# A change to a kernel

A Trainium2 kernel in Tile. Each change is traced through the code before it is run; then its result is given, and at the end why.

## The inputs

From the reference program:

~~~python
D_MODEL = 1024
BATCH = 1
SEQ = 256
DEPTH = 2
GRID_W = 64
CTX_LEN = 256
HEAD_DIM = 64
ROPE_THETA = 10000.0
A_HEADS = 6
A_KV_HEADS = 2
B_CH = 256
CONV_W = 31
C_HEADS = 6
C_KV_HEADS = 2
WINDOW = 128
BLOCK = 128
A_Q = A_HEADS * HEAD_DIM
A_KV = A_KV_HEADS * HEAD_DIM
C_Q = C_HEADS * HEAD_DIM
C_KV = C_KV_HEADS * HEAD_DIM
D_MIX = A_Q + B_CH + C_Q
D_IN = A_Q + 2 * A_KV + 2 * B_CH + C_Q + 2 * C_KV
N_GROUPS = 4
EXPERTS_PER_GROUP = 8
N_EXPERTS = N_GROUPS * EXPERTS_PER_GROUP
TOP_K = 2
D_EXPERT = 512
MOE_CHUNK = 256
N_MOD = 6
EPS = 1e-6
ATTN_SCALE = HEAD_DIM ** -0.5
kernel_name = "hymba_diffusion_hybrid_hmoe"
_drawn_inputs = setup_inputs
def setup_inputs(seed: int = 0) -> dict:
    key = jax.random.key(seed)
    ks = jax.random.split(key, 32)
    f32 = jnp.float32
    def nrm(k, shape, scale):
        return jax.random.normal(k, shape, f32) * scale
    D = D_MODEL
    return {
        "x": nrm(ks[0], (BATCH, SEQ, D), 1.0),
        "c": nrm(ks[1], (BATCH, D), 1.0),
        "ctx": nrm(ks[2], (BATCH, CTX_LEN, D), 1.0),
        "c_ctx": nrm(ks[3], (D,), 1.0),
        "norm1_g": 1.0 + nrm(ks[4], (DEPTH, D), 0.05),
        "norm2_g": 1.0 + nrm(ks[5], (DEPTH, D), 0.05),
        "w_mod": nrm(ks[6], (DEPTH, D, N_MOD * D), 0.5 * D ** -0.5),
        "b_mod": nrm(ks[7], (DEPTH, N_MOD * D), 0.02),
        "w_in": nrm(ks[8], (DEPTH, D, D_IN), D ** -0.5),
        "q_norm_g": 1.0 + nrm(ks[9], (DEPTH, HEAD_DIM), 0.05),
        "k_norm_g": 1.0 + nrm(ks[10], (DEPTH, HEAD_DIM), 0.05),
        "conv_w": nrm(ks[11], (DEPTH, CONV_W, 1, B_CH), CONV_W ** -0.5),
        "conv_b": nrm(ks[12], (DEPTH, B_CH), 0.02),
        "conv_ln_g": 1.0 + nrm(ks[13], (DEPTH, B_CH), 0.05),
        "conv_ln_b": nrm(ks[14], (DEPTH, B_CH), 0.02),
        "sink": nrm(ks[15], (DEPTH, C_HEADS), 0.5),
        "w_out": nrm(ks[16], (DEPTH, D_MIX, D), D_MIX ** -0.5),
        "w_group": nrm(ks[17], (DEPTH, D, N_GROUPS), D ** -0.5),
        "b_group": nrm(ks[18], (DEPTH, N_GROUPS), 0.01),
        "w_expert": nrm(ks[19], (DEPTH, D, N_EXPERTS), D ** -0.5),
        "b_expert": nrm(ks[20], (DEPTH, N_EXPERTS), 0.01),
        "w_gate": nrm(ks[21], (DEPTH, N_EXPERTS, D, D_EXPERT), D ** -0.5),
        "w_up": nrm(ks[22], (DEPTH, N_EXPERTS, D, D_EXPERT), D ** -0.5),
        "w_down": nrm(ks[23], (DEPTH, N_EXPERTS, D_EXPERT, D), D_EXPERT ** -0.5),
        "final_g": 1.0 + nrm(ks[24], (D,), 0.05),
    }
def setup_inputs(seed=0):
    import zlib
    import numpy as np
    out = dict(_drawn_inputs(seed))
    spreads = {}
    factors = {'norm1_g': 4.501,
     'q_norm_g': 8.0,
     'k_norm_g': 8.0,
     'conv_b': 7.155,
     'conv_ln_g': 4.529,
     'conv_ln_b': 8.0,
     'sink': 8.0,
     'b_group': 5.672,
     'b_expert': 5.447}
    for name, (base, spread) in spreads.items():
        noise = np.random.default_rng([zlib.crc32(name.encode()), seed]).standard_normal(out[name].shape)
        drawn = base * np.exp(spread * noise) if base else spread * noise
        out[name] = __import__('jax').numpy.asarray(drawn.astype(out[name].dtype))
    for name, factor in factors.items():
        out[name] = (out[name] * factor).astype(out[name].dtype)
    return out
~~~

## The kernel

This version passes the check below. Parts that the changes do not touch are left out, as marked.

~~~python
from contextlib import ExitStack
import numpy as np
import concourse.bass as bass
import concourse.tile as tile
from concourse import mybir
from concourse.bass import ds
from concourse._compat import with_exitstack
F32 = mybir.dt.float32
F32R = mybir.dt.float32r
BF = mybir.dt.bfloat16
I32 = mybir.dt.int32
AF = mybir.ActivationFunctionType
OP = mybir.AluOpType
# ... lines 14 to 16 left out
D = 1024
KC = D // 128
SEQ = 256
DEPTH = 2
# ... lines 21 to 30 left out
def trunk(ctx: ExitStack, tc: tile.TileContext, t_in, rope, out, cfg):
    nc = tc.nc
    pe, ve, sc, gp, sp = nc.tensor, nc.vector, nc.scalar, nc.gpsimd, nc.sync
    (x_d, c_d, ctx_d, cctx_d, n1_d, n2_d, wmod_d, bmod_d, win_d, qg_d, kg_d, cw_d, cb_d, lg_d, lb_d,
     sink_d, wout_d, wgrp_d, bgrp_d, wexp_d, bexp_d, wgate_d, wup_d, wdown_d, fg_d) = t_in
    ring = ctx.enter_context(tc.tile_pool(name="ring", bufs=1))
    per = ctx.enter_context(tc.tile_pool(name="per", bufs=1))
    sm = ctx.enter_context(tc.tile_pool(name="sm", bufs=2))
    rt = ctx.enter_context(tc.tile_pool(name="rt", bufs=1))
# ... lines 40 to 42 left out
    ps1 = ctx.enter_context(tc.tile_pool(name="ps1", bufs=4, space=PSUM))
    ctx.enter_context(tc.manual_schedule(engines={ET.SP}))
    def K4(name, shape=(128, 1024), dt=F32):
        return k4.tile(list(shape), dt, tag="k4", name=name)
# ... lines 47 to 55 left out
    def P2(name, dt=F32):
        return ps2.tile([128, 2, 512], dt, tag="p2", name=name)
    def P1(name, dt=F32):
        return ps1.tile([128, 512], dt, tag="p1", name=name)
    turn = [0]
    def slot(name):
        turn[0] += 1
        return ring.tile([128, 2048], F32, tag=f"ring{turn[0] % cfg['ring']}", name=name)
# ... lines 64 to 98 left out
    gp.iota(jp, pattern=[[1, 128]], base=0, channel_multiplier=-1)
    ident = per.tile([128, 128], F32, name="ident")
    ve.tensor_scalar(ident, jp, 0.0, None, op0=OP.is_equal)
    identr = per.tile([128, 128], F32R, name="identr")
    ve.tensor_copy(identr, ident)
    identb = per.tile([128, 128], BF, name="identb")
    ve.tensor_copy(identb, ident)
    tri = per.tile([128, 128], BF, name="tri")
    ve.tensor_scalar(tri, jp, 0.0, None, op0=OP.is_gt)
# ... lines 108 to 113 left out
    masks = per.tile([128, 2, 128], BF, name="masks")
# ... lines 115 to 117 left out
    gp.iota(i64i, pattern=[[1, 64]], base=1, channel_multiplier=0)
# ... lines 119 to 136 left out
    gp.iota(i16i, pattern=[[1, 16]], base=0, channel_multiplier=0)
# ... lines 138 to 157 left out
    for r, src in ((0, cb_d), (4, lg_d), (8, lb_d)):
# ... lines 159 to 164 left out
        gp.dma_start(t, bass.AP(tensor=src.tensor, offset=src.offset, ap=[[0, 128], [1, n]]))
# ... lines 166 to 177 left out
        sc.activation(sm.tile([128, 1], F32, name="warm"), after[:, 0:1], AF.Sqrt, scale=0.0)
# ... lines 179 to 190 left out
    xT = per.tile([128, KC, 512], F32, name="xT")
    ssq0 = per.tile([128, 4], F32, name="ssq0")
    for i in range(4):
        scr = K4("sqs")
        sc.activation(scr, xtok[i], AF.Square, accum_out=ssq0[:, i:i + 1])
# ... lines 196 to 198 left out
        dst = xT[:, :, 128 * i:128 * i + 128]
        src = pt.rearrange("p a (b f) -> p (a b) f", f=128)
# ... lines 201 to 216 left out
    def mod_load(l, m, c0, nc, load=load_k):
        f = 128 * nc
        nr = (1024 if load is load_k4 else 2048) // f * 128
        ws = [load(wmod_d[l][nr * a:nr * a + nr, 1024 * m + 128 * c0:1024 * m + 128 * c0 + f], "wm") for a in range(D // nr)]
# ... lines 221 to 273 left out
        ve.tensor_tensor(u, r, r, op=OP.mult)
        ve.scalar_tensor_tensor(u, u, -0.5, v, op0=OP.mult, op1=OP.mult)
        ve.scalar_tensor_tensor(r, u, 1.5, r, op0=OP.add, op1=OP.mult)
# ... lines 277 to 280 left out
    def modulate(l, r):
# ... lines 282 to 285 left out
        hs, ls = [], []
# ... lines 287 to 308 left out
    def split_w(w, n, name, tag="w", eng=None):
        h = K2(name + "h", (128, n), F32R, tag)
        sc.copy(h, w)
        lo = K2(name + "l", (128, n), F32R, tag)
        (eng or cfg_eng("wl")).tensor_tensor(lo, w, h.bitcast(F32), op=OP.subtract)
        return h, lo
# ... lines 315 to 354 left out
        ve.tensor_tensor(dst, t1, t2, op=OP.add)
# ... lines 356 to 367 left out
    def layer(l):
        last = l == DEPTH - 1
        NT = 2 if last else 4
# ... lines 371 to 380 left out
        h_mul, h_scale, h_shift, hH, hL = modulate(l, r1)
# ... lines 382 to 384 left out
        def load_kv(j):
            if j % 2 == 0:
                wkv.append(slot("wkv").rearrange("p (k f) -> p k f", f=512))
            rows = w[256 * j:256 * j + 256]
# ... lines 389 to 429 left out
        if l > 0:
            h_mul(0)
            h_scale(0)
            ws = Splits(wKV, 512)
# ... lines 434 to 445 left out
        def product_kv(k, wh, wl, tiles=range(4)):
# ... lines 447 to 451 left out
        order = ExitStack()
# ... lines 453 to 484 left out
        else:
            for k in range(KC):
# ... lines 487 to 490 left out
                product_kv(k, *ws.next())
        order.close()
# ... lines 493 to 496 left out
        V = K4("V", (128, 4, 256))
        kns = []
        for i in range(4):
            kv = pk[i].rearrange("p (g a f) -> p g a f", g=2, a=2)
            kn = K2("kn", (128, 4, 64))
            sc.copy(kn.rearrange("p (g h) d -> p g (h d)", g=2), kv[:, :, 0])
            sc.copy(V[:, i].rearrange("p (g f) -> p g f", g=2), kv[:, :, 1])
            kns.append(kn)
        todo_steps = []
        ca = K4("ca", (128, 2, 512))
        def tap(m, t):
            a = ca[:, m, :N].rearrange("p (s t) -> p s t", t=SEQ)
            g = gpad[:, m, :NS, t:t + SEQ]
            wt = cw[:, l, t, m:m + 1]
            if t == 0:
                ve.tensor_scalar(a, g, wt, vb[:, 2 * l + m:2 * l + m + 1], op0=OP.mult, op1=OP.add)
            else:
                ve.scalar_tensor_tensor(a, g, wt, a, op0=OP.mult, op1=OP.add)
# ... lines 515 to 519 left out
        def between(k):
            n = phase[0]
            with tc.manual_schedule(engines={ET.DVE}):
                for _ in range(cfg["st"][l][n][k]):
# ... lines 524 to 528 left out
        def project_q(g):
            if g == 0:
                t2 = [P2("pq") for _ in range(NS)]
                pq = [t2[i // 2][:, i % 2, 0:384] for i in range(NT)]
            else:
                pq = [P1("pq")[:, 0:384] for i in range(NT)]
            wQ = load_1024(w[:, 1152 * g:1152 * g + 384], "wq")
            ws = Splits(wQ, 384)
            for k in range(KC):
                wh, wl = ws.next()
                for i in range(NT):
                    for n, (ww, hh) in enumerate(passes(k, wh, wl)):
                        pe.matmul(pq[i], hh(k, 128 * i, 128), ww, start=k == 0 and n == 0, stop=k == KC - 1 and n == 2)
                between(k)
            return pq
        kH = [K4("kH", (128, 2, 512), F32R) for _ in range(2)]
        kL = [K4("kL", (128, 2, 512), F32R) for _ in range(2)]
        def key_rstd():
            r = head_rstd([kn[:, 0:2] for kn in kns], 2, "rk")
            for i in range(4):
                kn = kns[i]
                ve.tensor_tensor(kn[:, 0:2], kn[:, 0:2], r[:, i, :, None].to_broadcast([128, 2, 64]), op=OP.mult)
                gp.tensor_tensor(kn[:, 0:2], kn[:, 0:2], gqk[:, l, 1, None, :].to_broadcast([128, 2, 64]), op=OP.mult)
        def key_tile(i, two=False):
# ... lines 553 to 558 left out
            sc.copy(tH, kb)
            ve.tensor_tensor(tL, kb, tH.bitcast(F32), op=OP.subtract)
            pt2 = P2("pkt", F32R) if two else None
            for n, (src, dst) in enumerate(((tH, kH), (tL, kL))):
                pt = pt2[:, n] if two else P1("pkt", F32R)
                for h in range(4):
                    pe.transpose(pt[:, 128 * h:128 * h + 128], src[:, h].rearrange("p a d -> p (a d)"), identr)
                for g in range(2):
                    sc.copy(dst[g][:, :, 128 * i:128 * i + 128],
                            pt[:, 256 * g:256 * g + 256].bitcast(F32).rearrange("p (h t) -> p h t", h=2))
        pqs, q0 = [], []
        dsts = [[K4("qT", (128, 2, 512), F32R) for _ in range(3)] for _ in range(2)]
        qT = [lambda h, c0, n=128, dst=dst: dst[h // 2][:, h % 2, c0:c0 + n] for dst in dsts]
        def query_rstd():
            r = head_rstd(q0, 6, f"rq{NT}")
            for i in range(NT):
                ve.tensor_tensor(q0[i], q0[i], r[:, i, :, None].to_broadcast([128, 6, 64]), op=OP.mult)
                gp.tensor_tensor(q0[i], q0[i], gqk[:, l, 0, None, :].to_broadcast([128, 6, 64]), op=OP.mult)
        def query_tile(g, i, two=False):
# ... lines 578 to 582 left out
            pt2 = P2("pqt", F32R).rearrange("p a b -> p (a b)") if two else None
            for a, nh in ((0, 4), (4, 2)):
                t = K2("tq", (128, nh, 2, 64), F32R)
                v = src[:, a:a + nh]
                sc.copy(t[:, :, 0], v)
                ve.tensor_tensor(t[:, :, 1], v, t[:, :, 0].bitcast(F32), op=OP.subtract)
                pt = pt2[:, 128 * a:128 * a + 128 * nh] if two else P1("pqt", F32R)
                for h in range(nh):
                    pe.transpose(pt[:, 128 * h:128 * h + 128], t[:, h].rearrange("p a d -> p (a d)"), identr)
                for h in range(0, nh, 2):
                    sc.copy(dsts[g][(a + h) // 2][:, :, 128 * i:128 * i + 128],
                            pt[:, 128 * h:128 * h + 256].bitcast(F32).rearrange("p (h t) -> p h t", h=2))
        def gated_unit():
            if l == 0:
                pu = P2("pu")
                parts = [split_u(k, 1) for k in range(2)]
                for k in range(KC):
                    if k + 2 < KC:
# ... lines 601 to 605 left out
            ws = Splits(load_1024(w[:, 640:1152], "wU"), 512)
            pu = P2("pu")
            pu = [pu[:, o // 2, N * (o % 2):N * (o % 2) + N] for o in range(4)]
            for k in range(KC):
                wh, wl = ws.next()
                for o in range(4):
                    for n, (ww, hh) in enumerate(passes(k, wh, wl)):
                        pe.matmul(pu[o], ww[:, 128 * o:128 * o + 128], hh(k, 0, N), start=k == 0 and n == 0 and o % 2 == 0,
                                  stop=k == KC - 1 and n == 2 and o % 2 == 1)
# ... lines 615 to 617 left out
        def first_queries():
            pqs.append(project_q(0))
            for i in range(NT):
                qn = K2("qn", (128, 6, 64))
                sc.copy(qn, heads_of(pqs[0][i]))
                q0.append(qn)
            todo_steps.extend([query_rstd] + [lambda i=i: query_tile(0, i, phase[0] == 2) for i in range(NT)])
        todo_steps += [key_rstd] + [lambda i=i: key_tile(i, phase[0] == 2) for i in range(4)]
        for f in (gated_unit, first_queries) if cfg["u1"][l] else (first_queries, gated_unit):
# ... lines 627 to 632 left out
        def conv_norm():
            p = P1("cm")
# ... lines 635 to 637 left out
            for m in range(2):
                ve.tensor_tensor(ca[:, m, :N], ca[:, m, :N], p[:, :N], op=OP.subtract)
# ... lines 640 to 645 left out
            pr = P1("cr")
            row_bcast(pr, r, NT)
            for m in range(2):
# ... lines 649 to 652 left out
                sc.copy(cH[:, m, :N], y[:, :N])
                ve.tensor_tensor(cL[:, m, :N], y[:, :N], cH[:, m, :N].bitcast(F32), op=OP.subtract)
            sqrt_table(y)
        cH = K4("cH", (128, 2, 512), F32R)
        cL = K4("cL", (128, 2, 512), F32R)
        def unit(g, j, i):
            nb = 1 if i < 2 else 2
            S = P2("S")
            for b in range(nb):
                for h in range(2):
                    q = qT[g](3 * h + j, 128 * (i + b))
                    masked = g == 1 and i < 2
                    o, ks = (S[:, h, :], slice(0, 512)) if i < 2 else (S[:, h, 256 * b:256 * b + 256], slice(256, 512))
                    pe.matmul(o, q, kH[g][:, h, ks], start=True, stop=False)
                    pe.matmul(o, q, kL[g][:, h, ks], start=False, stop=not masked)
                    if masked:
                        pe.matmul(S[:, h, 128 - 128 * i:256 - 128 * i], identb, masks[:, i], start=False, stop=True)
# ... lines 670 to 679 left out
            P = K4("P", (128, 2, 512))
# ... lines 681 to 687 left out
            if g == 1:
                es = sm.tile([128, 4], F32, name="es")[:, :n]
                ve.tensor_tensor(es.rearrange("p (h b) -> p h b", b=nb), nm.rearrange("p (h b) -> p h b", b=nb), ns,
                                 op=OP.subtract)
# ... lines 692 to 695 left out
            PT = K4("PT", (128, 2, 512))
            for h in range(2):
                pt = P1("pT")
                for kt in range(4):
                    pe.transpose(pt[:, 128 * kt:128 * kt + 128], P[:, h, 128 * kt:128 * kt + 128], ident)
                (sc.copy if h else ve.tensor_copy)(PT[:, h], pt)
            po = P1("po")
# ... lines 703 to 709 left out
            for b in range(nb):
                for h in range(2):
                    pe.matmul(po[64 * h:64 * h + 64, 256 + 128 * b:384 + 128 * b],
                              rl[:, h * nb + b:h * nb + b + 1].to_broadcast([128, 64]), ident, start=True, stop=True)
            nq = 128 * nb
            rs = K2("ars", (128, nq), tag="a")
            sc.copy(rs, po[:, 256:256 + nq])
            ve.tensor_tensor(rs, po[:, 0:nq], rs, op=OP.mult)
            mh = qT[g](j, 128 * i, nq)
            sc.copy(mh, rs)
            ve.tensor_tensor(qT[g](3 + j, 128 * i, nq), rs, mh.bitcast(F32), op=OP.subtract)
        conv(len(taps))
        n = 0
        for g in range(2):
            for j in range(3):
                for i in range(2 if last else 3):
# ... lines 726 to 738 left out
        def chunked(a):
            return a.rearrange("t (a p k) -> t a k p", a=2, k=4)
        def bcast_row(m, s, name, of=lambda a: a):
            t = K4(name)
            p = P2(name)
            for k in range(KC):
                pe.transpose(p[:, k // 4, (k % 4) * 128:(k % 4) * 128 + 128],
                             mod[l][:, m, k, s:s + 1].to_broadcast([128, 128]), ident)
            t_ = t if of is not chunked else t.rearrange("t (a k p) -> t a k p", a=2, k=4)
            sc.copy(t_, of(p.rearrange("p a b -> p (a b)")))
            return t
        def router_bias():
            p = P1("pcb")
            for k in range(KC):
                pe.matmul(p[0:2, :64], mod[l][:, 3, k, :], wr[:, k, :], start=k == 0, stop=k == KC - 1)
            c2 = sm.tile([2, 64], F32, name="c2")
            sc.copy(c2, p[0:2, :64])
            cb = rt.tile([128, 2, 36], F32, name="cb")
            for s in range(NS):
                pe.matmul(p[:, 128 * s + 128:128 * s + 192], ident[0:2, s:s + 1].to_broadcast([2, 128]), c2, start=True, stop=True)
            ve.tensor_tensor(cb[:, :NS], p[:, 128:128 + 128 * NS].rearrange("p (s e) -> p s e", s=NS)[:, :, 0:36],
                             rb[:, l, None, :].to_broadcast([128, NS, 36]), op=OP.add)
            return cb
        uT = []
# ... lines 763 to 779 stand in the diff
            for n, (ww, mm) in enumerate(((w[0], mh), (w[0], ml), (w[1], mh))):
                pe.matmul(po, ww[:, 128 * o4:128 * o4 + 128], mm, start=c == order[0] and n == 0, stop=c == order[-1] and n == 2)
        NB = NT // 2
        nn = 128 * NB
        U = lambda k, c0, n: uT[k // 2][:, k % 2, c0:c0 + n]
        sq_ = {}
        def residual(o, po):
            for s in range(NS):
                sl = slice(256 * s, 256 * s + 256)
                ve.scalar_tensor_tensor(xT[:, o, sl], po[:, sl], mod[l][:, 2, o, s:s + 1], xT[:, o, sl], op0=OP.mult, op1=OP.add)
            q = sq_[o] = square(o, N)
            if 0 < o < KC - 2:
                gp.tensor_tensor(sq_[0][:, :N], sq_[0][:, :N], q[:, :N], op=OP.add)
            if o % 2 == 0:
                uT.append(K4("uT", (128, 2, 512)))
            for s in range(NS):
                sl = slice(256 * s, 256 * s + 256)
                sc.activation(uT[-1][:, o % 2, sl], xT[:, o, sl], AF.Identity, scale=amod[l][:, 1, o, s:s + 1])
        def logits(k):
# ... lines 799 to 805 stand in the diff
            return (wgate_d, wup_d)[m][l, 2 * pr + e][512 * a:512 * a + 512].rearrange("(p k) f -> p k f", k=4)
        def down(a, e, pr):
            return wdown_d[l, 2 * pr + e][256 * a:256 * a + 256].rearrange("(p k) d -> p k d", k=2)
        def down_half(h, e, pr):
            return [wdown_d[l, 2 * pr + e][256 * a:256 * a + 256, 512 * h:512 * h + 512].rearrange("(p k) d -> p k d", k=2)
# ... lines 811 to 814 left out
        def preload():
            key = keys.pop(0)
            pre[key] = load_rows(weights_of(*key), "wp")
        def preload_k4():
            key = keys.pop(0)
            src = weights_of(*key)
            n = src.shape[1] // 2
            t = []
            for b in range(2):
                v = K4("wp", (128, n, src.shape[2]))
                sp.dma_start(v, src[:, n * b:n * b + n])
                t.append(v)
            pre[key] = t
        if cfg["xs"]:
            key = keys.pop(cfg["xk"])
            src = weights_of(*key)
            xs = extra.enter_context(tc.tile_pool(name=f"xs{l}", bufs=1)).tile([128, *src.shape[1:]], F32, name="xs")
            sp.dma_start(xs, src)
            pre[key] = xs
        late_mod = mod_load(*todo.pop(0), 0, 8) if todo else None
        for _ in range(cfg["ring"]):
# ... lines 836 to 857 stand in the diff
        wrA = []
        for s in range(NS):
            t = K2("wrA", (128, KC, 64))
            gp.tensor_tensor(t, wr, amod[l][:, 1, :, s, None].to_broadcast([128, KC, 64]), op=OP.mult)
            wrA.append(t)
        Brow = []
        for c in order[cfg["wo1"]:4]:
# ... lines 865 to 868 left out
        Brow.append(bcast_row(3, 0, "Brow", chunked))
        pl = P2("pl")[:, 0]
        for o in range(4):
            if o == 3:
                ps = P1("ps")
                sum_tokens(ps, sq_[0], NT, True, False)
            for i in range(4):
                product(po_[o][:, :N], o, order[4 + i], late[order[4 + i]])
            if o == 0 and NS > 1:
                Brow.append(bcast_row(3, 1, "Brow", chunked))
# ... lines 879 to 885 left out
        sum_tokens(ps, sq_[6], NT, False, False)
        logits(6)
        sum_tokens(ps, sq_[7], NT, False, True)
        logits(7)
        r2 = rstd(ps[:, :NT], NT, D, f"n2{NT}")
# ... lines 891 to 915 stand in the diff
        lv = plt[:, :128 * NB].rearrange("p (b h e) -> p h b e", b=NB, h=2)[:, :, :, 0:36]
        for t in range(NT):
            ve.scalar_tensor_tensor(lg[:, t], lv[:, t // NB, t % NB], r2[:, t:t + 1], cb[:, t // 2], op0=OP.mult, op1=OP.add)
        tmp = [K2("rt", (128, 4, 4, 32)) for _ in range(2)]
# ... lines 920 to 923 left out
        def T1(name):
            return rt.tile([128, 4], F32, name=name)[:, :NT]
        bc = lambda a, n: a[:, :, None].to_broadcast([128, NT, n])
        row = lambda a, n: a[:, None, :].to_broadcast([128, NT, n])
        glog, elog = lg[:, :, 0:4], lg[:, :, 4:36]
        gmx = T1("gmx")
        ve.tensor_reduce(gmx, glog, axis=AX.X, op=OP.max)
        xo = []
# ... lines 932 to 942 stand in the diff
            ve.scalar_tensor_tensor(q, q, 64.0, row(ids, n), op0=OP.mult, op1=OP.add)
            ix = T1(name)
            ve.tensor_reduce(ix, q, axis=AX.X, op=OP.min)
            return ix
        gix = first_max(glog, gmx, eid[:, :4], 4, "gix")
        em = T("em", 32)
        ve.tensor_tensor(em, row(gid, 32), bc(gix, 32), op=OP.not_equal)
        el = T("el", 32)
        ve.scalar_tensor_tensor(el, em, NEG, elog, op0=OP.mult, op1=OP.add)
        m1 = T1("m1")
        ve.tensor_reduce(m1, el, axis=AX.X, op=OP.max)
# ... lines 954 to 967 stand in the diff
                src = weights_of(*key)
                v = xT[:, 4 * i:4 * i + 4].rearrange("p k f -> p (k f)").rearrange("p (k f) -> p k f", f=src.shape[2])
                sp.dma_start(v, src)
                pre[key] = v
# ... lines 972 to 974 left out
        ve.tensor_reduce(m2, el2, axis=AX.X, op=OP.max)
        i2 = first_max(el2, m2, eid, 32, "i2")
        s2 = T("s2", 32)
        ve.tensor_tensor(s2, row(eid, 32), bc(i2, 32), op=OP.is_equal)
        sel = T("sel", 32)
        ve.tensor_tensor(sel, s1, s2, op=OP.add)
# ... lines 981 to 1000 stand in the diff
            sc.activation(ge, ge, AF.Exp)
            e2 = T1("e2")
            ve.tensor_tensor(e2, m2, m1, op=OP.subtract)
            sc.activation(e2, e2, AF.Exp)
            gval = T1("gval")
            ve.tensor_reduce(gval, ge, axis=AX.X, op=OP.add)
            ve.reciprocal(gval, gval)
            w1 = T1("w1")
            ve.tensor_scalar(w1, e2, 1.0, None, op0=OP.add)
            ve.reciprocal(w1, w1)
            ve.tensor_tensor(w1, w1, gval, op=OP.mult)
            w2 = T1("w2")
            ve.tensor_tensor(w2, w1, e2, op=OP.mult)
            wt = rt.tile([128, 4, 32], F32, name="wt")[:, :NT]
            ve.tensor_tensor(wt, s1, bc(w1, 32), op=OP.mult)
            ve.tensor_tensor(s2, s2, bc(w2, 32), op=OP.mult)
            ve.tensor_tensor(wt, wt, s2, op=OP.add)
# ... lines 1018 to 1031 stand in the diff
                pe.matmul(pc, YH[:, 128 * o:128 * o + 128], oht, start=True, stop=False)
                pe.matmul(pc, YL[:, 128 * o:128 * o + 128], oht, start=False, stop=True)
                for s in range(2):
                    sl = slice(256 * s, 256 * s + 256)
                    ve.scalar_tensor_tensor(xT[:, o, sl], pc[:, sl], mod[l][:, 5, o, s:s + 1], xT[:, o, sl],
                                            op0=OP.mult, op1=OP.add)
            def t_major(t, hf):
                pc = new("pc")
                o_, sl = oht[:, 128 * t:128 * t + 128], slice(512 * hf, 512 * hf + 512)
                pe.matmul(pc, o_, YH[:, sl], start=True, stop=False)
                pe.matmul(pc, o_, YL[:, sl], start=False, stop=True)
                ve.tensor_tensor(xo[t][:, sl], xo[t][:, sl], pc, op=OP.add)
            if last:
                return [lambda t=t, hf=hf: t_major(t, hf) for hf in range(2) for t in range(2)]
            return [lambda o=o: d_major(o) for o in range(KC)]
        def y_tiles():
            return K4("YH", (128, 1024), F32R), K4("YL", (128, 1024), F32R), K4("Yg") if last else None
        def split_y(py, h, rows, tiles):
            YH, YL, y = tiles
            sl = slice(512 * h, 512 * h + 512)
            py = py[:rows]
            if last:
                ve.tensor_tensor(y[:rows, sl], py, g2r[:rows, sl], op=OP.mult)
                py = y[:rows, sl]
            sc.copy(YH[:rows, sl], py)
# ... lines 1057 to 1063 stand in the diff
                n = NT // 2 if qd == 0 else NT
                for t in range(0, NT, n):
                    ve.tensor_tensor(OH[:, t:t + n], pos[:, t:t + n, 4 * qd:4 * qd + 4, None].to_broadcast([128, n, 4, 64]),
                                     i64[:, None, None, :].to_broadcast([128, n, 4, 64]), op=OP.is_equal)
            def gather(k):
                if k % 2 == 0:
                    cur["p"] = P1("pg")
                p = cur["p"]
                dst = p[:, 256 * (k % 2):256 * (k % 2) + 256]
                for t in range(NT):
                    rhs = OH[:, t].rearrange("p e s -> p (e s)")
                    pe.matmul(dst, hH[t][:, 128 * k:128 * k + 128], rhs, start=t == 0, stop=False)
                    pe.matmul(dst, hL[t][:, 128 * k:128 * k + 128], rhs, start=False, stop=t == NT - 1)
                if k % 2:
# ... lines 1078 to 1083 stand in the diff
                    for t in range(NT):
                        pe.matmul(pw[:, 4 * e:4 * e + 4], OH[:, t, 2 * e:2 * e + 2].rearrange("p e s -> p (e s)"),
                                  whl[:, t, 4 * qd + 2 * e:4 * qd + 2 * e + 2].rearrange("p e s -> p (e s)"),
                                  start=t == 0, stop=t == NT - 1)
                w8 = sm.tile([128, 2, 2, 2], F32, name="w8")
                for e in range(2):
# ... lines 1090 to 1096 stand in the diff
                return lambda k: t[:, k]
            n = 1 if m == 2 else 2
            return lambda k: t[k // n][:, k % n]
        def pair(pr, xg, ws, burst, final, finish):
            p = P2("pgu")
            for m in range(2):
                for a in range(2):
                    w_ = (load_rows_two([weights_of(pr, m, a, e) for e in range(2)], "we") if final else
                          [weight(m, a, e, pr) for e in range(2)])
                    for k in range(4 * a, 4 * a + 4):
                        for e in range(2):
                            pe.matmul(p[64 * e:64 * e + 64, m, :], xg[:, k, 64 * e:64 * e + 64], w_[e](k % 4),
                                      start=k == 0, stop=k == KC - 1)
# ... lines 1110 to 1116 left out
            ve.scalar_tensor_tensor(act, p[:, 1], ws, sil, op0=OP.mult, op1=OP.mult)
            burst(1)
            pt = P1("pat")
            for f in range(4):
                pe.transpose(pt[:, 128 * f:128 * f + 128], act.rearrange("s (a p k) -> s a k p", a=2, k=2)[:, f // 2, f % 2], ident)
            actT = K2("actT", tag="w")
            sc.copy(actT, pt)
# ... lines 1124 to 1126 left out
            def slots():
                pb = P1("pb")
                se = sm.tile([32, 2, 64], F32R, name="se")
                gp.tensor_copy(se, ident[:32, 2 * pr:2 * pr + 2, None].to_broadcast([32, 2, 64]))
                pe.matmul(pb[:, :N], se.rearrange("p a b -> p (a b)"), posT[:, :N], start=True, stop=True)
# ... lines 1132 to 1138 left out
            if final:
                for h in range(2):
                    py = P2("py")[:, 0]
# ... lines 1142 to 1148 left out
                    if h == 0 or not last:
# ... lines 1150 to 1152 left out
            py = P2("py")
# ... lines 1154 to 1165 left out
        def overflow_count():
            nbl = rt.tile([32, 1], F32, name="nbl")
            full = rt.tile([32, 8], F32, name="full")
            ve.tensor_tensor(full, cnt.to_broadcast([32, 8]), thr, op=OP.is_gt)
            ve.tensor_reduce(nbl, full, axis=AX.X, op=OP.add)
            return nbl
        def overflow(nbl):
            pe_ = P1("pends")
            pe.matmul(pe_[:, :32], nbl.to_broadcast([32, 128]), upto, start=True, stop=True)
            ends = rt.tile([128, 32], F32, name="ends")
# ... lines 1176 to 1179 left out
            tab = rt.tile([128, 17], F32, name="tab")
# ... lines 1181 to 1183 left out
            off = rt.tile([128, 16], F32, name="off")
            ve.tensor_reduce(off, before, axis=AX.X, op=OP.max)
            ve.tensor_tensor(off, i16, off, op=OP.subtract)
            ve.tensor_scalar(off, off, 1.0, float(CAP), op0=OP.add, op1=OP.mult)
            tabi = rt.tile([128, 17], I32, name="tabi")
            ve.tensor_scalar(tabi, tab, 31.0, None, op0=OP.min)
            return tabi, off
        def overflow_blocks(tabi, off):
            nblk = nc.values_load(tabi[0:1, 16:17], min_val=0, max_val=16)
            sb = {n: K2(n, s, d, "w" if s == (128, 512) else "t") for n, s, d in (
                ("bOH", (128, 4, 64), F32R), ("boht", (64, 512), F32R), ("bx", (128, KC, 64), F32),
                ("bsil", (128, 512), F32), ("bact", (128, 512), F32), ("bactT", (128, 512), F32))}
            sb["y"] = y_tiles()
            sb["w"] = [K4("bw", (128, 2, 512)) for _ in range(2)]
            sb["p"] = [P1("bp") for _ in range(2)]
            sb["p2"] = P2("bp2")
# ... lines 1200 to 1203 left out
        def block(i, e, off, sb):
            pc = rt.tile([128, 4], F32, name="bpos")[:, :NT]
            ve.tensor_copy(pc[:, :, None], pos[:, :, ds(e, 1)])
            oc = rt.tile([128, 1], F32, name="boff")
            ve.tensor_copy(oc, off[:, ds(i, 1)])
            ve.tensor_scalar(pc, pc, oc, None, op0=OP.subtract)
            wc = rt.tile([128, 4], F32, name="bw")[:, :NT]
            ve.tensor_copy(wc[:, :, None], wt[:, :, ds(e, 1)])
# ... lines 1212 to 1216 left out
            for h in range(2):
                p = sb["p"][h]
                for t in range(NT):
                    pe.matmul(p[:64], OHx[:, t], hH[t][:, 512 * h:512 * h + 512], start=t == 0, stop=False)
                    pe.matmul(p[:64], OHx[:, t], hL[t][:, 512 * h:512 * h + 512], start=False, stop=t == NT - 1)
                ve.tensor_copy(rows_[:64, 512 * h:512 * h + 512], p[:64])
            p = sb["p"][0]
            for k in range(KC):
                pe.transpose(p[:, 64 * k:64 * k + 64], rows_[:64, 128 * k:128 * k + 128], ident[:64, :64])
            xg = sb["bx"]
            ve.tensor_copy(xg.rearrange("p k s -> p (k s)"), p)
            p = sb["p"][1]
            for t in range(NT):
                pe.transpose(p[:64, 128 * t:128 * t + 128], OHf[:, t], ident)
            oht = sb["boht"]
            sc.copy(oht[:, :N], p[:64, :N])
# ... lines 1233 to 1235 left out
            ws = rt.tile([64, 1], F32, name="bws")
            ve.tensor_copy(ws, p[:64, 0:1])
            p = sb["p2"]
            for m, src in enumerate((wgate_d, wup_d)):
                for k2_ in range(4):
                    w_ = sb["w"][k2_ % 2]
                    rows = src[l, ds(e, 1), 512 * (k2_ // 2):512 * (k2_ // 2) + 512, :].rearrange("o (p k) f -> p (o k) f", k=4)
                    gp.dma_start(w_, rows[:, 2 * (k2_ % 2):2 * (k2_ % 2) + 2])
                    for b in range(2):
                        k = 2 * k2_ + b
                        pe.matmul(p[:64, m, :], xg[:, k, :], w_[:, b, :], start=k == 0, stop=k == KC - 1)
            sil, act, actT = sb["bsil"], sb["bact"], sb["bactT"]
            sc.activation(sil[:64], p[:64, 0], AF.Silu)
            ve.scalar_tensor_tensor(act[:64], p[:64, 1], ws, sil[:64], op0=OP.mult, op1=OP.mult)
            pt = sb["p"][1]
            for f in range(4):
                pe.transpose(pt[:, 64 * f:64 * f + 64], act[:64, 128 * f:128 * f + 128], ident[:64, :64])
            sc.copy(actT[:, :256], pt[:, :256])
            for f in range(4):
                w_ = sb["w"][f % 2]
                gp.dma_start(w_, wdown_d[l, ds(e, 1), 128 * f:128 * f + 128, :].rearrange("o p (h d) -> p (o h) d", h=2))
# ... lines 1257 to 1259 left out
                split_y(p[:, h], h, 64, sb["y"])
            YH, YL = sb["y"][:2]
            turn = [0]
            def new(name):
                turn[0] ^= 1
# ... lines 1265 to 1276 stand in the diff
            if not last:
                adders = row_adders(YH, YL, oht)
                for o in range(4 * h, 4 * h + 4):
                    adders[o]()
                    q = sq_[o] = square(o, N)
                    if o in (1, 2, 3):
                        gp.tensor_tensor(sq_[0], sq_[0], q, op=OP.add)
                if h == 1:
                    p = P1("ss1")
                    for i, o in enumerate((0, 4, 5, 6, 7)):
# ... lines 1287 to 1289 left out
            if h == 0:
                adders = row_adders(YH, YL, oht)
                for t in range(2):
                    adders[t]()
                    sc.activation(scr[t][:, 0:512], xo[t][:, 0:512], AF.Square, accum_out=ssf[:, t, 0:1])
                    gp.tensor_tensor(xo[t][:, 0:512], xo[t][:, 0:512], fg[:, 0:512], op=OP.mult)
                return
            for q in range(2):
                sl = slice(512 + 256 * q, 768 + 256 * q)
                ve.tensor_tensor(Yg[:, sl], py[:, 256 * q:256 * q + 256], g2r[:, sl], op=OP.mult)
            for q in range(2):
                sl = slice(512 + 256 * q, 768 + 256 * q)
                for t in range(2):
                    pc = P1("pc")
                    pe.matmul(pc[:, :256], oht[:, 128 * t:128 * t + 128].bitcast(F32), Yg[:, sl], start=True, stop=True)
                    ve.tensor_tensor(xo[t][:, sl], xo[t][:, sl], pc[:, :256], op=OP.add)
                    sc.activation(scr[t][:, sl], xo[t][:, sl], AF.Square, accum_out=ssf[:, t, q + 1:q + 2])
# ... lines 1307 to 1309 left out
            for t in range(2):
                sl = slice(512, 1024)
                ve.scalar_tensor_tensor(scr[t][:, sl], xo[t][:, sl], r[:, t:t + 1], fg[:, sl], op0=OP.mult, op1=OP.mult)
                sc.activation(scr[t][:, 0:512], xo[t][:, 0:512], AF.Identity, scale=r[:, t:t + 1])
                for sl in (slice(0, 512), slice(512, 1024)):
                    sp.dma_start(out[0, 128 * t:128 * t + 128, sl], scr[t][:, sl])
# ... lines 1316 to 1325 stand in the diff
                    n = 6 if qd else 0
                    mine, steps = (steps[:n], steps[n:]) if e == 0 else (steps, [])
                    hot = 1 if len(mine) > 4 else 0
                    at = [adders[:3] + mine[:hot] if qd or e else [weights], mine[hot:6], adders[3:5], adders[5:]]
                    at[3] += mine[6:]
                    if not mine:
                        at[1], at[2] = at[2], []
                    if qd == 0 and e == 0:
                        at[0].append(lambda: table.append(overflow_count()))
                        at[1].append(lambda: table.append(overflow(table.pop())))
                    def burst(i):
                        for f in at[i]:
                            f()
                    final = qd == 7 and e == 1
                    if final and last:
                        fg = K4("fg")
                        bcast_load(fg, fg_d, D)
                        scr = [K4("fs") for _ in range(2)]
                        ssf = sm.tile([128, 2, 3], F32, name="ssf")
                    adders = pair(2 * qd + e, cur[0][e], cur[1][:, e:e + 1], burst, final, finish)
            cur = nxt
            if qd == 1:
                extra.close()
            if qd == 5:
                overflow_blocks(*table[0])
# ... lines 1351 to 1355 left out
_CFG = {"g0": 6, "hv": (3,), "fpri": 1000, "kw": ((12, 6), (6, 4)), "prex": 2, "ff": (3, 2), "n0": 0, "wo1": 2,
        "pre": (3, 4), "ring": 8, "k4": 18, "k2": {"w": 6, "t": 7, "m": 1, "a": 2}, "tls": 1, "ha": (), "xs": 1,
# ... lines 1358 to 1369 left out
def build(shapes, cfg=None):
# ... lines 1371 to 1375 left out
    with tile.TileContext(nc, schedule_with_timeline_sim=bool((cfg or _CFG).get("tls"))) as tc:
        trunk(tc, t_in, rope, out, cfg or _CFG)
# ... lines 1378 to 1385 left out
~~~

## The check

Each version is built for the chip and then run in the instruction-level simulator with its race detector on. The run must end, and the outputs must be finite and agree with the reference within bounds. A version can fail by a data race, a semaphore race, a deadlock, NaN or inf, wrong values, a read of memory that it has not written, or a refusal by the build. The simulator fills memory that was never written with NaN and refuses most reads of bytes that still belong to an earlier tile. Tile gives a tile its slot at its first write; tiles of one tag take their slots in the order in which the code first writes them, while other ready work may be reordered; a deadlock over slots is found when the kernel is built. The race detector takes semaphore waits and drains, with what follows from them, as order. Queue order serves between TensorE's matmuls and transposes, except in the row-tile case below; on another engine it does not order a compute instruction's write after an earlier compute instruction's read, whatever the distance. It also counts as data races, when nothing orders them, two engines on one PSUM bank and 32-partition quadrant, reads included; two matmuls from different row tiles of one tiling mode into one bank and quadrant; and two Pool instructions in which different Q7 cores both read or both write the same 16 partitions, the cores being counted from each operand's start partition. A wait on an engine's compute instruction covers its earlier compute instructions. Most reads of SBUF or PSUM bytes last written under another tensor's name are refused, padding included.

## Change 1, to the kernel above

~~~diff
--- before.py
+++ after.py
@@ -763,17 +763,17 @@
         finish_mods(l, 4)
         if last:
             finish_mods(l, 5)
-        def load_wo(oh):
-            t = [slot("wo").rearrange("p (c f) -> p c f", f=512) for _ in range(2)]
-            cols = slice(512 * oh, 512 * oh + 512)
+        def load_wo():
             src = wout_d[l]
-            for h in range(2):
-                hp = slice(64 * h, 64 * h + 64)
-                sp.dma_start(t[0][hp, 0:3, :], src[192 * h:192 * h + 192, cols].rearrange("(j d) f -> d j f", d=64))
-                sp.dma_start(t[1][hp, 1:4, :], src[640 + 192 * h:832 + 192 * h, cols].rearrange("(j d) f -> d j f", d=64))
-            sp.dma_start(t[0][:, 3, :], src[384:512, cols])
-            sp.dma_start(t[1][:, 0, :], src[512:640, cols])
-            return lambda c: t[c // 4][:, c % 4, :]
+            t = [slot("wo").rearrange("p (c f) -> p c f", f=1024) for _ in range(4)]
+            for n, part in enumerate((((0, 0, 2),), ((0, 128, 1), (1, 640, 1)), ((0, 704, 2),))):
+                for h in range(2):
+                    for i, r, m in part:
+                        r += 192 * h
+                        sp.dma_start(t[n][64 * h:64 * h + 64, i:i + m, :], src[r:r + 64 * m].rearrange("(j d) f -> d j f", d=64))
+            sp.dma_start(t[3], src[384:640].rearrange("(c p) f -> p c f", p=128))
+            at = {c: (i // 2, i % 2) for i, c in enumerate(order)}
+            return lambda oh, c: t[at[c][0]][:, at[c][1], 512 * oh:512 * oh + 512]
         order = (0, 1, 2, 5, 6, 7, 3, 4)
         def product(po, o4, c, w):
             mh, ml = mixed(c)
@@ -799,7 +799,7 @@
             for hf in range(2):
                 pe.matmul(pl[64 * hf:64 * hf + 64, :nn], wrA[hf % NS][:, k, :], xT[:, k, nn * hf:nn * hf + nn],
                           start=k == 0, stop=k == KC - 1)
-        wo = [load_wo(0), load_wo(1)]
+        wo = load_wo()
         pp2 = [P2("pwo"), P2("pwo")]
         pre = {}
         def gate_up(m, a, e, pr):
@@ -836,22 +836,22 @@
             preload()
         def first_half(cs):
             for c in cs:
-                w = split_w(wo[0](c), 512, "w")
+                w = split_w(wo(0, c), 512, "w")
                 for o in range(4):
                     product(pp2[o // 2][:, o % 2, :N], o, c, w)
         first_half(order[:6])
         cb = router_bias()
         po_ = [P1("pwo") for _ in range(4)]
         for i in range(cfg["wo1"]):
-            w = split_w(wo[1](order[i]), 512, "w")
+            w = split_w(wo(1, order[i]), 512, "w")
             for o in range(4):
                 product(po_[o][:, :N], o, order[i], w)
         first_half(order[6:])
         late = {}
         for c in order[cfg["wo1"]:]:
             t = K4("wo2", (128, 2, 512), F32R)
-            sc.copy(t[:, 0], wo[1](c))
-            ve.tensor_tensor(t[:, 1], wo[1](c), t[:, 0].bitcast(F32), op=OP.subtract)
+            sc.copy(t[:, 0], wo(1, c))
+            ve.tensor_tensor(t[:, 1], wo(1, c), t[:, 0].bitcast(F32), op=OP.subtract)
             late[c] = (t[:, 0], t[:, 1])
         rorder = ExitStack()
         rorder.enter_context(tc.manual_schedule(engines={ET.PE, ET.DVE, ET.Activation, ET.Pool}))
@@ -891,25 +891,29 @@
         ls = K2("ls")[:, :nn]
         sc.copy(ls, pl[:, :nn])
         plt = P1("plt")
-        hH = [K4("hH", (128, 1024), F32R) for _ in range(NT)]
-        hL = [K4("hL", (128, 1024), F32R) for _ in range(NT)]
+        hH, hL, ht, hf = {}, {}, {}, {}
+        def turned(t, ks=range(KC)):
+            if t not in ht:
+                ht[t] = P2("ht")
+            for k in ks:
+                pe.transpose(ht[t][:, k // 4, (k % 4) * 128:(k % 4) * 128 + 128], U(k, 128 * t, 128), ident)
         def tokens(t):
-            p = P2("ht")
-            for k in range(KC):
-                pe.transpose(p[:, k // 4, (k % 4) * 128:(k % 4) * 128 + 128], U(k, 128 * t, 128), ident)
-            h = K4("h")
-            p = p.rearrange("p a b -> p (a b)")
+            hf[t] = K4("h")
+            hH[t] = K4("hH", (128, 1024), F32R)
+            p = ht[t].rearrange("p a b -> p (a b)")
             rows = lambda a: a.rearrange("t (a k p) -> t a k p", a=2, k=4)
             for a in range(2):
-                ve.scalar_tensor_tensor(rows(h)[:, a], chunked(p)[:, a], r2[:, t:t + 1], rows(Brow[t // 2])[:, a],
+                ve.scalar_tensor_tensor(rows(hf[t])[:, a], chunked(p)[:, a], r2[:, t:t + 1], rows(Brow[t // 2])[:, a],
                                         op0=OP.mult, op1=OP.add)
-            sc.copy(hH[t], h)
-            (ve if t in cfg["hv"] else gp).tensor_tensor(hL[t], h, hH[t].bitcast(F32), op=OP.subtract)
-        for t in range(NT // 2):
-            tokens(t)
-            if t == 0:
-                for b in range(NB):
-                    pe.transpose(plt[:, 128 * b:128 * b + 128], ls[:, 128 * b:128 * b + 128], ident)
+            sc.copy(hH[t], hf[t])
+        def low(t):
+            hL[t] = K4("hL", (128, 1024), F32R)
+            ve.tensor_tensor(hL[t], hf[t], hH[t].bitcast(F32), op=OP.subtract)
+        turned(0, range(4))
+        for b in range(NB):
+            pe.transpose(plt[:, 128 * b:128 * b + 128], ls[:, 128 * b:128 * b + 128], ident)
+        turned(0, range(4, KC))
+        turned(1)
         for _ in range(2):
             preload_k4()
         lg = rt.tile([128, 4, 36], F32, name="lg")[:, :NT]
@@ -932,11 +936,11 @@
         def own_rows():
             for t in range(2):
                 xo.append(K4("xo"))
-                p = P2("xot")
-                for k in range(KC):
-                    pe.transpose(p[:, k // 4, (k % 4) * 128:(k % 4) * 128 + 128], xT[:, k, 128 * t:128 * t + 128], ident)
-                sc.copy(xo[t], p.rearrange("p a b -> p (a b)"))
-            return bcast_row(5, 0, "g2r")
+                for a in range(2):
+                    p = P1("xot")
+                    for k in range(4):
+                        pe.transpose(p[:, 128 * k:128 * k + 128], xT[:, 4 * a + k, 128 * t:128 * t + 128], ident)
+                    sc.copy(xo[t][:, 512 * a:512 * a + 512], p)
         def first_max(v, mx, ids, n, name):
             q = T("fm", n)
             ve.tensor_tensor(q, v, bc(mx, n), op=OP.is_lt)
@@ -954,14 +958,10 @@
         i1 = first_max(el, m1, eid, 32, "i1")
         s1 = T("s1", 32)
         ve.tensor_tensor(s1, row(eid, 32), bc(i1, 32), op=OP.is_equal)
-        for t in range(NT // 2, NT):
-            tokens(t)
         if late_mod:
             late_mod()
         if last:
-            g2r = own_rows()
-        for _ in range(cfg["pre"][l] - 2):
-            preload_k4()
+            own_rows()
         if last:
             for i in range(cfg["prex"]):
                 key = keys.pop(0)
@@ -981,20 +981,18 @@
         selb = rt.tile([128, 4, 32], BF, name="selb")[:, :NT]
         ve.tensor_copy(selb, sel)
         def keep_warm(n):
-            if n:
-                p = P1("warm")
-                for _ in range(n):
-                    pe.matmul(p, identr, hH[0][:, 0:512], start=True, stop=True)
-        keep_warm(cfg["kw"][l][0])
+            p = P1("warm")
+            for _ in range(n):
+                pe.matmul(p[:, 0:256], identb, masks.rearrange("p a b -> p (a b)"), start=True, stop=True)
         pp = P1("pp")
         for t in range(NT):
             for u in range(t + 1):
                 pe.matmul(pp[:, 32 * t:32 * t + 32], tri if u == t else onesb, selb[:, u, :], start=u == 0, stop=u == t)
         for u in range(NT):
             pe.matmul(pp[:32, 128:130], selb[:, u, :], onesb[:, 0:2], start=u == 0, stop=u == NT - 1)
+        tokens(0)
         pos = rt.tile([128, 4, 32], F32, name="pos")[:, :NT]
         ve.scalar_tensor_tensor(pos, pp[:, :32 * NT].rearrange("p (t e) -> p t e", e=32), 1.0, sel, op0=OP.add, op1=OP.mult)
-        keep_warm(cfg["kw"][l][1])
         def expert_weights():
             ge = T("ge", 4)
             ve.tensor_tensor(ge, glog, bc(gmx, 4), op=OP.subtract)
@@ -1018,14 +1016,12 @@
             whl = rt.tile([128, 4, 32, 2], F32R, name="whl")[:, :NT]
             ve.tensor_copy(whl[:, :, :, 0], wt)
             ve.tensor_tensor(whl[:, :, :, 1], wt, whl[:, :, :, 0].bitcast(F32), op=OP.subtract)
-            cnt = rt.tile([32, 1], F32, name="cnt")
-            ve.tensor_copy(cnt, pp[:32, 128:129])
             ppt = P1("ppt")
             for t in range(NT):
                 pe.transpose(ppt[:32, 128 * t:128 * t + 128], pos[:, t, :], ident)
             posT = K2("posT", (32, 512), F32R)
             sc.copy(posT[:, :N], ppt[:32, :N])
-            return wt, whl, cnt, posT
+            return wt, whl, posT
         def row_adders(YH, YL, oht, new=P1):
             def d_major(o):
                 pc = new("pc")
@@ -1057,7 +1053,7 @@
             ve.tensor_tensor(YL[:rows, sl], py, YH[:rows, sl].bitcast(F32), op=OP.subtract)
         def quad(qd):
             OH = K4("OH", (128, 4, 4, 64), F32R)
-            xg = [K4("xg", (128, KC, 128)) for e in range(2)]
+            xg = [K4("xg", (128, KC, 128)) for e in range(2)] if qd else []
             ws = sm.tile([128, 2], F32, name="ws")
             cur = {}
             def onehot():
@@ -1078,6 +1074,19 @@
                     v = p.rearrange("p (b e s) -> p b e s", b=2, e=2)
                     for e in range(2):
                         sc.copy(xg[e][:, k - 1:k + 1, :], v[:, :, e])
+            def gather_all(t):
+                if t == 0:
+                    xg.extend(K4("xg", (128, KC, 128)) for e in range(2))
+                    cur["all"] = [P1("pg") for _ in range(KC // 2)]
+                rhs = OH[:, t].rearrange("p e s -> p (e s)")
+                for k in range(KC):
+                    dst = cur["all"][k // 2][:, 256 * (k % 2):256 * (k % 2) + 256]
+                    pe.matmul(dst, hH[t][:, 128 * k:128 * k + 128], rhs, start=t == 0 and k % 2 == 0, stop=False)
+                    pe.matmul(dst, hL[t][:, 128 * k:128 * k + 128], rhs, start=False, stop=t == NT - 1 and k % 2 == 1)
+                    if t == NT - 1 and k % 2:
+                        v = cur["all"][k // 2].rearrange("p (b e s) -> p b e s", b=2, e=2)
+                        for e in range(2):
+                            sc.copy(xg[e][:, k - 1:k + 1, :], v[:, :, e])
             def weights():
                 pw = P1("pw")
                 for e in range(2):
@@ -1090,7 +1099,7 @@
                     ve.tensor_tensor(w8[:, e], pw[:, 4 * e:4 * e + 4].rearrange("p (a b) -> p a b", b=2),
                                      half[:, :, None].to_broadcast([128, 2, 2]), op=OP.mult)
                 ve.tensor_reduce(ws, w8.rearrange("p e a b -> p e (a b)"), axis=AX.X, op=OP.add)
-            return (xg, ws), [onehot, weights] + [lambda k=k: gather(k) for k in range(KC)]
+            return (xg, ws), [onehot, weights] + [lambda k=k: gather(k) for k in range(KC)], gather_all
         def weight(m, a, e, pr):
             t = pre.pop((pr, m, a, e), None) or load_rows(weights_of(pr, m, a, e), "we")
             if not isinstance(t, list):
@@ -1265,12 +1274,24 @@
                 return sb["p"][turn[0]]
             for f in row_adders(YH[:64], YL[:64], oht[:, :N], new):
                 f()
-        (cur, steps), table = quad(0), []
-        onehot, weights = steps[:2]
-        gathers = steps[2:]
-        for f in [onehot] + gathers:
-            f()
-        wt, whl, cnt, posT = expert_weights()
+        (cur, (onehot, weights, *_), gather_all), table = quad(0), []
+        onehot()
+        cnt = rt.tile([32, 1], F32, name="cnt")
+        ve.tensor_copy(cnt, pp[:32, 128:129])
+        if last:
+            g2r = bcast_row(5, 0, "g2r")
+        for t in range(1, NT):
+            if t > 1:
+                turned(t)
+            tokens(t)
+            low(t - 1)
+            keep_warm(8)
+        low(NT - 1)
+        for _ in range(cfg["pre"][l] - 2):
+            preload_k4()
+        for t in range(NT):
+            gather_all(t)
+        wt, whl, posT = expert_weights()
         rorder.close()
         def finish(h, tiles, oht, py):
             YH, YL, Yg = tiles
@@ -1316,10 +1337,10 @@
         man = lambda: tc.manual_schedule(engines={ET.PE, ET.DVE, ET.Activation})
         adders = []
         for qd in range(8):
-            nxt, steps = quad(qd + 1) if qd < 7 and (qd or cfg["n0"]) else (None, [])
+            nxt, steps, _ = quad(qd + 1) if qd < 7 and (qd or cfg["n0"]) else (None, [], None)
             for e in range(2):
                 if qd == 0 and e == 1 and not cfg["n0"]:
-                    nxt, steps = quad(1)
+                    nxt, steps, _ = quad(1)
                 if not last and qd == 7 and e == 1:
                     trans.enter_context(tc.manual_schedule(engines={ET.PE, ET.DVE, ET.Activation, ET.Pool}))
                 with man():
~~~

### Trace

1. The hunks, in diff order.
 - `load_wo()`: four ring tiles of [128,2,1024] replace two calls of two; rows and columns are remapped and `wo(oh, c)` is the accessor.
 - `wo = load_wo()` and its four uses change with it.
 - `tokens` is split into `turned` (P2 `ht`), `tokens` (K4 `h`, `hH`) and `low` (K4 `hL`, now always DVE).
 - `own_rows` uses P1 halves. `g2r` moves out of it.
 - The later `preload_k4` calls move behind the tokens, so behind `prex`.
 - `keep_warm` uses `identb`/`masks`. `tokens(0)` goes between the `pp` matmuls and `pos`.
 - `cnt` leaves `expert_weights`.
 - `quad` returns a third item; `gather_all` holds four P1 banks; `xg` of quad 0 starts empty.
 - The driver after `quad(0)` is rewritten, and the pair loop unpacks three items.

2. Output weights: does each `c` find its old rows? `order` = (0,1,2,5,6,7,3,4), so `at` gives 0→(0,0), 1→(0,1), 2→(1,0), 5→(1,1), 6→(2,0), 7→(2,1), 3→(3,0), 4→(3,1). For h=1, the old c=2 rows were 192+128=320 up; the new part `(0, 128, 1)` gives r=320. Old c=5 was 640+192h, matching `(1, 640, 1)`. Old c=6,7 were 704 and 768 plus 192h, matching `(0, 704, 2)`. `src[384:640]` with `(c p)` gives 384 for c=3 and 512 for c=4. Both partition halves and both 1024-wide rows of all four tiles are written. The column slice `512 * oh` matches the old `cols`. `order` is assigned before `wo = load_wo()` runs. Values agree.

3. Ring slots: four tiles as before, then `late_mod`'s loads, then eight preloads on SP in code order. Could a preload wait for a reader that needs a later SP load? The readers of `wo` are `first_half`, the `wo1` loop and `late`; all their DMAs were issued earlier on SP. Slots 0 and 1 free later than before, which costs time only.

4. PSUM pair tiles. `ps1` takes four banks; the allocation line of `ps2` is left out, but eight banks leave room for two P2 tiles. `pl` is read by `sc.copy(ls, pl[:, :nn])` before `turned(0)`. `ht[0]` and `ht[1]` then hold both P2 slots until `tokens(0)`. Who wants P2 between? The routing chain has none; `own_rows` was moved to P1; `bcast_row(5, 0, "g2r")` comes after `tokens(0)` and takes that slot. `late_mod()` runs inside this window, and its body (lines 221 on) is left out. A P2 tile there would likely be a cycle. That cannot be settled from the printed lines.

5. For NT=4, first trips: `tokens(0)` frees `ht[0]`; t=1: `tokens(1)` frees `ht[1]`; t=2: `turned(2)` takes the first slot, then `tokens(2)`; t=3: `turned(3)` takes the second, then `tokens(3)`. PE never asks for a P2 whose reader sits later in the queue. `turned(0, range(4))` fills half 0 and `range(4, KC)` fills half 1, so `chunked(p)` reads only written columns. `ls` is copied before the `plt` transposes.

6. P1 banks. In `own_rows` each `xot` is released by its `sc.copy`; `plt` is finished once `lg` is computed. `pp` is read by `pos` and by `ve.tensor_copy(cnt, pp[:32, 128:129])`, both before `gather_all`. `warm` has no reader and is released by its own matmuls. So are four banks free for `pg`? Yes: had `cnt` stayed in `expert_weights`, `pp` would have blocked the fourth. `ppt` comes after the `xg` copies free `pg`.

7. Accumulation in `gather_all`. Bank k//2 holds two groups. At t=0, k=0 uses `start=True`: the Trainium skill's PSUM page says this clears the bits of the bank in the written quadrants, here all four, and sets those of columns 0..255. For k=1, `start=False` meets clear bits in columns 256..511 and overwrites; `hL` then adds. At t=1 (middle) and t=3 (last) everything adds. No second start hits the bank. The even group gets no `stop`, but the same PSUM page calls that flag without observable effect on hardware. The copy at t=NT-1 and odd k follows both groups; PE goes on in another bank. Values are the same sums as `gather`, in another order.

8. K4 slots, 18. Layer 0 before `tokens(0)`: uT 4, Brow 2, pre 4 = 10. `h0,hH0` 12, OH 13, `h1,hH1` 15, `hL0` 16; `h0` and `Brow[0]` free, 14. `h2,hH2,hL1` 17, minus `h1` = 16; `turned(3)` frees uT, 12. `h3,hH3,hL2` 15, `hL3` 16 before any release; afterwards pre 4, OH, hH 4, hL 4 = 13. Preload 2 and xg 2 make 17.

9. Layer 1: uT is free after `turned(1)`. At the end pre 8, xo 2, OH, g2r, hH 2, hL 2, xg 2 = 18 exactly, with `h1` and Brow gone. Does the last xg wait for something behind it? `low(1)` and `tokens(1)` precede it, so no.

10. First-write order: the early `preload_k4` tiles may wait on SP behind ring preloads that need `late_mod`. Between them and `late_mod()` no printed line first-writes a K4 now; formerly `tokens(2)` and `tokens(3)` did. That is looser, not tighter.

11. Keys in layer 1: `prex` now takes keys before the last two K4 preloads. Shapes [128,4,512] and [128,2,1024] are both 2048 elements, which fits four xT rows. `weight` tells list from tile and looks up by key, so values hold. Later release: at the first Y tiles, hH/hL 4, xo 2, g2r, xg[1], up to 4 pre, Y 3 = 15; in the second pair, even with OH and two xg, 18. The xT DMA follows `own_rows`, a tracked dependence.

12. Names and operands. `xg.extend` fills the very list returned in `cur`. The star unpacking takes steps 0 and 1; all `quad` calls unpack three. `hH`/`hL` as dictionaries are only indexed in printed lines. `keep_warm` multiplies bf16 `identb` [128,128] by `masks` as [128,256], both SBUF, into one bank: legal. `low` reads SBUF on DVE. `g2r` is bound before the row adders run.

13. Weighing: no definite fault was met. The one open place is `late_mod()` with both P2 slots held, which would be a deadlock if its hidden body takes a P2. The riskiest visible access is the shared-bank accumulation of `gather_all`, closed by `start=t == 0 and k % 2 == 0`; its bank demand is closed by the moved `cnt` copy. The forecast is that the version passes.

Verdict before the run: it passes the check (chance of passing: 78 in 100).

### Result

The version passed the check. It also gave the right result on a Trainium2 chip.

## Why change 1 passed

A near version deadlocked:

~~~text
DeadlockException: Deadlock detected!
Tile se_3990 (needed by I-3991, InstTensorCopy from kernel.py::1145) is waiting for a slot of tag 'se' (without tag= or offset=, a tile's tag is its name) of pool 'sm' (bufs=2); all of that tag's slots are held by se_3583, se_3758.
Tile we_3596 (needed by I-3597, InstDMACopy from kernel.py::77) is waiting for a slot of tag 'ring7' of pool 'ring' (bufs=1); all of that tag's slots are held by wp_2778.
Tile pg_3396 (needed by I-3409, InstMatmult from kernel.py::1090) is waiting for a slot of tag 'p1' of pool 'ps1' (bufs=4); all of that tag's slots are held by pg_3393, pg_3394, pg_3395, pp_3309.
[cut]
~~~

From that version to this one (the hunks that bear on the fault; 8 others are left out):

~~~diff
--- before.py
+++ after.py
@@ -1022,6 +1017,4 @@
             ve.tensor_copy(whl[:, :, :, 0], wt)
             ve.tensor_tensor(whl[:, :, :, 1], wt, whl[:, :, :, 0].bitcast(F32), op=OP.subtract)
-            cnt = rt.tile([32, 1], F32, name="cnt")
-            ve.tensor_copy(cnt, pp[:32, 128:129])
             ppt = P1("ppt")
             for t in range(NT):
@@ -1283,4 +1277,6 @@
         (cur, (onehot, weights, *_), gather_all), table = quad(0), []
         onehot()
+        cnt = rt.tile([32, 1], F32, name="cnt")
+        ve.tensor_copy(cnt, pp[:32, 128:129])
         if last:
             g2r = bcast_row(5, 0, "g2r")
@@ -1292,7 +1288,9 @@
             keep_warm(8)
         low(NT - 1)
+        for _ in range(cfg["pre"][l] - 2):
+            preload_k4()
         for t in range(NT):
             gather_all(t)
-        wt, whl, cnt, posT = expert_weights()
+        wt, whl, posT = expert_weights()
         rorder.close()
         def finish(h, tiles, oht, py):
~~~

The tightest place is `cur["all"] = [P1("pg") for _ in range(KC // 2)]`: it needs four banks of `p1`, and `ps1` has `bufs=4`. All four must be free before the last gathers can finish. `pp` holds one until its last reader, `ve.tensor_copy(cnt, pp[:32, 128:129])`, which now stands right after `onehot()`, ahead of every `gather_all`.

In the near version that copy stood in `expert_weights`, called after the gathers. Its message has pg_3396, needed by matmul I-3409, waiting while pg_3393, pg_3394, pg_3395 and pp_3309 hold the slots.

The cycle is likely this, since the message names the slot holders but not the queue links. The copy sits on DVE behind operations that need the `AF.Exp` results. Those activations sit on ScalarE behind the `xg` copies. The first of these wait for matmuls of t = NT-1, which sit on TensorE behind I-3409. `rorder` keeps all those queues in code order.

The deciding rule is that Tile releases a tile's slot only after all of its accesses; the message lists pp_3309 as still a holder. The se_3990 and we_3596 entries are likely later work held up behind this, and the message is cut. In the kernel before the change, `gather` took one `pg` bank per two k, so a held `pp` left three to rotate.

The trace in hindsight. Right. Step 6 decided it: four `pg` banks are needed, and "had `cnt` stayed in `expert_weights`, `pp` would have blocked the fourth", which is what the near version's message shows. It did not trace the loop through DVE and ScalarE.

One sentence of step 3 is false: "Slots 0 and 1 free later than before". The old first tile held c = 0 to 3 and was read until `first_half(order[6:])`. The new one holds c = 0 and 1, and its last reader is the `wo1` loop, which stands earlier in the code. Only the second tile, with c = 2 and 5, is read later than before, in the `late` loop. The verdict did not rest on this. The K4 totals recount to 17 in layer 0 and 18 of 18 in layer 1.

Step 4 left `late_mod()` open on a body and a `ps2` line that are not printed. The pass settles that no slot deadlock arises there, as it does for the `hL`, `xg` and preload order in steps 8 to 10. Step 11's "up to 4 pre" is an estimate on key order that is left out. The on-chip run agrees with step 7's shared-bank accumulation.

To carry over. When a change makes a block hold every slot of a PSUM tag at once under a fixed queue order, find the last reader of each earlier tile of that tag and check that it stands before the block, not behind work that waits for the block's results.
